# A change to a kernel

A Trainium2 kernel in raw Bass. Each change is traced through the code before it is run; then its result is given, and at the end why.

## The inputs

From the reference program:

~~~python
D_MODEL = 1024
BATCH = 1
SEQ = 256
DEPTH = 2
GRID_W = 64
CTX_LEN = 256
N_HEADS = D_MODEL // 128
HEAD_DIM = 64
V_DIM = 2 * HEAD_DIM
QK_WIDTH = N_HEADS * 2 * HEAD_DIM
V_WIDTH = N_HEADS * V_DIM
F_GROUPS = 4
F_WIDTH = D_MODEL // 2
F_GROUP_DIM = F_WIDTH // F_GROUPS
IN_WIDTH = 2 * QK_WIDTH + V_WIDTH + F_WIDTH
Q_BLOCK = 128
ROPE_THETA = 10000.0
ROPE_AXIS_DIM = HEAD_DIM // 2
ROPE_HALF = ROPE_AXIS_DIM // 2
ATTN_SCALE = HEAD_DIM ** -0.5
N_EXPERTS = 16
N_GROUPS = 4
EXPERTS_PER_GROUP = N_EXPERTS // N_GROUPS
TOP_K = 2
D_EXPERT = D_MODEL // 2
EPS = 1e-6
kernel_name = "hybrid_diffattn_fourier_groupmoe_dit"
_drawn_inputs = setup_inputs
def setup_inputs(seed: int = 0) -> dict:
    key = jax.random.key(seed)
    ks = jax.random.split(key, 24)
    f32 = jnp.float32
    L, D = DEPTH, D_MODEL
    nrm = lambda k, shape, s: jax.random.normal(k, shape, f32) * s
    return {
        "x": nrm(ks[0], (BATCH, SEQ, D), 1.0),
        "c": nrm(ks[1], (BATCH, D), 1.0),
        "ctx": nrm(ks[2], (BATCH, CTX_LEN, D), 1.0),
        "c_ctx": nrm(ks[3], (D,), 1.0),
        "w_ada": nrm(ks[4], (L, D, 6 * D), 0.5 * D ** -0.5),
        "b_ada": nrm(ks[5], (L, 6 * D), 0.02),
        "g_norm1": 1.0 + nrm(ks[6], (L, D), 0.02),
        "w_in": nrm(ks[7], (L, D, IN_WIDTH), D ** -0.5),
        "lam_qk": nrm(ks[8], (L, 4, HEAD_DIM), 0.1),
        "g_subln": 1.0 + nrm(ks[9], (L, V_DIM), 0.02),
        "w_attn_out": nrm(ks[10], (L, V_WIDTH, D), V_WIDTH ** -0.5),
        "w_four_out": nrm(ks[11], (L, F_WIDTH, D), F_WIDTH ** -0.5),
        "w_gate": nrm(ks[12], (L, D, 2 * D), D ** -0.5),
        "b_gate": nrm(ks[13], (L, 2 * D), 0.02),
        "w_out": nrm(ks[14], (L, D, D), D ** -0.5),
        "g_norm2": 1.0 + nrm(ks[15], (L, D), 0.02),
        "w_router": nrm(ks[16], (D, N_EXPERTS), D ** -0.5),
        "b_router": nrm(ks[17], (N_EXPERTS,), 0.01),
        "w_e_gate": nrm(ks[18], (L, N_EXPERTS, D, D_EXPERT), D ** -0.5),
        "w_e_up": nrm(ks[19], (L, N_EXPERTS, D, D_EXPERT), D ** -0.5),
        "w_e_down": nrm(ks[20], (L, N_EXPERTS, D_EXPERT, D), D_EXPERT ** -0.5),
        "g_final": 1.0 + nrm(ks[21], (D,), 0.02),
    }
def setup_inputs(seed=0):
    import zlib
    import numpy as np
    out = dict(_drawn_inputs(seed))
    spreads = {}
    factors = {'g_norm1': 4.028, 'lam_qk': 3.019, 'g_subln': 3.098, 'b_gate': 4.179, 'g_final': 2.75}
    for name, (base, spread) in spreads.items():
        noise = np.random.default_rng([zlib.crc32(name.encode()), seed]).standard_normal(out[name].shape)
        drawn = base * np.exp(spread * noise) if base else spread * noise
        out[name] = __import__('jax').numpy.asarray(drawn.astype(out[name].dtype))
    for name, factor in factors.items():
        out[name] = (out[name] * factor).astype(out[name].dtype)
    return out
~~~

## The kernel

This version passes the check below. Parts that the changes do not touch are left out, as marked.

~~~python
import math
from contextlib import ExitStack
import numpy as np
import concourse.bass as bass
from concourse import mybir
F32 = mybir.dt.float32
F32R = mybir.dt.float32r
I32 = mybir.dt.int32
U32 = mybir.dt.uint32
ACT = mybir.ActivationFunctionType
ALU = mybir.AluOpType
AX = mybir.AxisListType
P = 128
D = 1024
KT = D // P
T = 512
SEQ = 256
# ... lines 18 to 41 left out
CAP = (128, 64)
# ... lines 43 to 99 left out
def build(nc, x, c, ctx_tok, c_ctx, w_ada, b_ada, g_norm1, w_in, lam_qk, g_subln, w_attn_out,
# ... lines 101 to 112 left out
    KB = 1024
# ... lines 114 to 119 left out
    X = view("x_feat", [P, KT, T], F32, rX)
# ... lines 121 to 137 left out
    rinv = view("rinv", [P, T], F32, rQ + 6 * KB)
    xn = view("xn", [P, 2, T], F32, rQ + 8 * KB)
# ... lines 140 to 266 left out
    tile_done = sem("tile_done")
    free_act, free_dve = sem("free_act"), sem("free_dve")
# ... lines 269 to 272 left out
    n_sq, n_squ, n_xn, n_hf, n_hi, n_lo = (sem(f"n_{k}") for k in ("sq", "squ", "xn", "hf", "hi", "lo"))
    norms = {"n1_0": 0, "n2_0": 1, "n1_1": 2, "n2_1": 3}
# ... lines 275 to 297 left out
    col0 = [0, SEQ]
# ... lines 299 to 343 left out
    for i in range(DEPTH):
# ... lines 345 to 363 left out
        add_tile((i, "rb"), "dve")
# ... lines 365 to 395 left out
    def wait_emptied(eng, key):
        eng.wait_ge(*emptied(plan[key]))
# ... lines 398 to 407 left out
        before = exp0[0] // WS if slot(n) < WS else 2 * AG * 4 // AB
# ... lines 409 to 445 left out
    def turned(t, cap):
        return t[:, :, :].rearrange("p (b k) t -> p b k t", k=4)[:, :, :, 0:cap]
    def turned_ps(b0, nb, cap):
        return ps[:, b0:b0 + nb, 0:4 * cap].rearrange("p b (k t) -> p b k t", k=4)
# ... lines 450 to 458 left out
    def _(sp):
# ... lines 460 to 471 left out
        for i in range(DEPTH):
# ... lines 473 to 482 left out
            def weights(n, w, e, it=None):
                for ch in range(4):
                    if w is w_e_down:
                        src = w[i, e, ch * P:(ch + 1) * P, :].rearrange("p (h n) -> p h n", h=2)
                    else:
                        src = w[i, e, CK * ch * P:CK * (ch + 1) * P, :].rearrange("(p k) n -> p k n", k=CK)
                    load(sp, n + ch, src, it, 24)
            if i == 0:
                for e in range(2):
                    weights(nb + 8 * e, w_e_gate, e)
                    weights(nb + 8 * e + 4, w_e_up, e)
                with sp.Fori(0, NE // 2 - 1) as it:
                    for j in range(2):
                        weights(nb + 16 + 12 * j, w_e_down, 2 * it + j, it)
                        weights(nb + 20 + 12 * j, w_e_gate, 2 * it + j + 2, it)
                        weights(nb + 24 + 12 * j, w_e_up, 2 * it + j + 2, it)
                for e in (NE - 2, NE - 1):
                    weights(nb + EXP_CHUNKS * NE - 4 * (NE - e), w_e_down, e)
            else:
                for n, (kind, e, ch) in enumerate(r_stream):
                    if n < RAW:
                        sp.wait_ge(lo_ready, nb - RAW + n + 1)
                    elif n == RAW:
                        sp.wait_ge(w_used, nb)
                    elif n == 16:
                        sp.wait_ge(h_out[i], 16 * len(tiles[i]))
                    elif n >= RING:
                        sp.wait_ge(r_used, n - RING + 1)
                    if kind == "d":
                        src = w_e_down[i, e, ch * P:(ch + 1) * P, :].rearrange("p (h n) -> p h n", h=2)
                    else:
                        src = (w_e_gate if kind == "g" else w_e_up)[i, e, CK * ch * P:CK * (ch + 1) * P, :].rearrange(
                            "(p k) n -> p k n", k=CK)
                    sp.dma_start(r_slot(n), src).then_inc(r_in[n % RING], 16)
            sp.wait_ge(rt_loc[i], 1)
            over = sp.value_load(most[0:1, 0:1], min_val=0, max_val=T)
            nt = len(tiles[i])
            with sp.If(over > CAP[i]):
                if i == 0:
                    sp.wait_ge(lo_ready, exp0[i] + NE * EXP_CHUNKS)
                else:
                    sp.wait_ge(r_used, len(r_stream))
                with sp.Fori(0, NE) as e:
                    first = sp.value_load(starts[0:1, bass.ds(e, 1)], min_val=0, max_val=2 * T)
                    for r in range(nt):
                        k = e * nt + r
                        sp.wait_ge(f_go[i], k + 1)
                        sp.dma_start(xg[:, 0, :], hsort[bass.ds(first + r * P, P), :]).then_inc(f_in[i], 16)
                        for m, w in enumerate((w_e_gate, w_e_up)):
                            sp.dma_start(raw[:, 4 * m:4 * m + 4, :, :].rearrange("p s k n -> p (s k) n"),
                                         w[i, e].rearrange("(k p) n -> p k n", p=P)).then_inc(f_in[i], 16)
                        sp.wait_ge(f_pe[i], k * 4 + 2)
                        sp.dma_start(raw[:, 0:4, :, :].rearrange("p s k n -> p (s k n)").rearrange("p (k n) -> p k n", n=D),
                                     w_e_down[i, e].rearrange("(k p) n -> p k n", p=P)).then_inc(f_dn[i], 16)
                        sp.wait_ge(f_dve[i], k * 5 + 5)
                        sp.dma_start(yrows[i][bass.ds(first + r * P, P), :], ytile[:, 0, :]).then_inc(f_out[i], 16)
                        sp.wait_ge(f_out[i], (k + 1) * 16)
                        sp.sem_inc(f_go[i], 1)
        for t in range(2):
            sp.wait_ge(out_ready, t + 1)
            sp.dma_start(out[0, t * P:(t + 1) * P, :], outt[:, t, :]).then_inc(out_done, 16)
        sp.wait_ge(out_done, 32)
    @block.gpsimd
    def _(pool):
        pool.memset(cond[:, :, :], 0.0).then_inc(filled, 1)
        pool.memset(epst[:, :], EPS).then_inc(filled, 1)
        pool.memset(zrow[:, :], 0.0).then_inc(filled, 1)
        load_vectors(pool, 1)
        pool.dma_start(lamv[:, :, :], lam_qk.rearrange("(a l) m d -> a (l m) d", a=1)
                       .to_broadcast([P, 4 * DEPTH, HD])).then_inc(lam_in, 16)
        pool.dma_start(wr[:, :, :], w_router.rearrange("(k p) n -> p k n", p=P)).then_inc(small_in, 16)
        pool.dma_start(brb[:, :], b_router.rearrange("(a n) -> a n", a=1).to_broadcast([P, NE])).then_inc(small_in, 16)
        pool.wait_ge(filled, 3)
        pool.wait_ge(n_lo, KT)
        for r in range(T // P, ROWS // P):
            pool.dma_start(hsort[r * P:(r + 1) * P, :], zrow[:, :]).then_inc(pad_out, 16)
        for i in range(DEPTH):
            wait_all_emptied(pool, (i, "n1"))
            pool.wait_ge(roped[i], 1)
            pool.dma_start(xkeep, X[:, :, :].rearrange("p k t -> p (k t)")).then_inc(x_kept[i], 16)
# ... lines 563 to 575 stand in the diff
                    if e >= 2:
                        pool.wait_ge(e_xt, NE * i + e - 1)
                    pool.indirect_dma_start(xg[0:cap, e % 2, :], None, hbuf,
                                            bass.IndirectOffsetOnAxis(ap=ids[0:cap, e:e + 1], axis=0),
                                            bounds_check=T - 1, oob_is_err=False).then_inc(e_in[e % 2], 16)
                def store(e):
                    pool.wait_ge(e_ya, NE * i + e + 1)
                    pool.wait_ge(e_yd, NE * i + e + 1)
                    if e:
                        pool.wait_ge(e_out[i][(e - 1) % 2], 16 * ((e + 1) // 2))
                        pool.sem_inc(y_free[i], 1)
                    pool.indirect_dma_start(ybuf, bass.IndirectOffsetOnAxis(ap=row_of[0:cap, e:e + 1], axis=0),
                                            ytile[0:cap, e % 2, :], None,
                                            bounds_check=ROWS - 1, oob_is_err=False).then_inc(e_out[i][e % 2], 16)
                pool.wait_ge(h_out[i], 16 * len(tiles[i]))
                wait_emptied(pool, (i, "ids", 0))
                for e in range(4):
                    fetch(e)
                pool.wait_ge(ids_out, 3)
                pool.wait_ge(rt_loc[i], 1)
                for e in range(NE):
                    store(e)
                    if e + 4 < NE:
                        fetch(e + 4)
                for j in range(2):
                    pool.wait_ge(e_out[i][j], 16 * (NE // 2))
            else:
                def fetch(p):
                    if p >= 2:
                        pool.wait_ge(u_t, NE + p - 1)
                    pool.indirect_dma_start(xg[:, p % 2, :], None, hbuf, bass.IndirectOffsetOnAxis(ap=ids[:, p:p + 1], axis=0),
                                            bounds_check=T - 1, oob_is_err=False).then_inc(u_in[p % 2], 16)
                def store(e):
                    pool.wait_ge(u_y, NE + e + 1)
                    pool.indirect_dma_start(yhalf, bass.IndirectOffsetOnAxis(ap=row_of[:, e:e + 1], axis=0),
                                            ytile1[:, e % 2, :], None,
                                            bounds_check=2 * ROWS - 1, oob_is_err=False).then_inc(e_out[i][e % 2], 16)
                pool.wait_ge(h_out[i], 16 * len(tiles[i]))
                wait_emptied(pool, (i, "ids", 0))
                fetch(0)
                fetch(1)
                wait_emptied(pool, (i, "ids", 3))
                fetch(2)
                pool.wait_ge(rt_loc[i], 1)
                for e in range(NE):
                    store(e)
                    if e % 2 == 0 and e // 2 + 3 < NE // 2:
                        fetch(e // 2 + 3)
                for j in range(2):
                    pool.wait_ge(e_out[i][j], 16 * (NE // 2))
            over = pool.value_load(most[0:1, 0:1], min_val=0, max_val=T)
            with pool.If(over > CAP[i]):
                if i == 0:
                    pool.wait_ge(pad_out, 16 * (ROWS // P - T // P))
                for t in tiles[i]:
                    pool.dma_start(y1[:, t, :], hbuf[t * P:(t + 1) * P, :]).then_inc(f_sort[i], 16)
                pool.wait_ge(f_sort[i], 16 * len(tiles[i]))
                for s in range(2):
                    for t in tiles[i]:
                        pool.indirect_dma_start(hsort, bass.IndirectOffsetOnAxis(ap=loc[:, s, t:t + 1], axis=0),
                                                y1[:, t, :], None).then_inc(f_sort[i], 16)
                pool.wait_ge(f_sort[i], 48 * len(tiles[i]))
                pool.sem_inc(f_go[i], 1)
                pool.wait_ge(f_out[i], 16 * NE * len(tiles[i]))
            for t in tiles[i]:
                for s, dst in enumerate((y1, y2)):
                    pool.indirect_dma_start(dst[:, t, :], None, yrows[i][0:2 * P * len(tiles[i]), :],
                                            bass.IndirectOffsetOnAxis(ap=loc[:, s, t:t + 1], axis=0)).then_inc(y_in[t], 16)
    @block.tensor
    def _(pe):
        def turn_vectors(i, src):
            take_tile(pe, ("vec", i))
            pe.wait_ge(vec_in[i], 16 * 8)
            pe.transpose(bank(("vec", i))[:, 0:V_ROWS], src[0:V_ROWS, :], ident[0:V_ROWS, 0:V_ROWS]).then_inc(tile_done, 1)
        pe.wait_ge(cst_in, 16)
        pe.wait_ge(tok_in, 32)
        for k in range(KT):
            take_tile(pe, ("x0", k))
            for t in range(4):
                m = pe.transpose(bank(("x0", k))[:, t * P:(t + 1) * P], tok0[:, t, k * P:(k + 1) * P], ident)
# ... lines 656 to 679 left out
        def norm_sum(name, key, c0, ks=range(KT)):
            o = KT * norms[name]
            if ks[0] == 0:
                take_tile(pe, key)
            for k in ks:
                pe.wait_ge(n_sq, o + k + 1)
                m = pe.matmul(bank(key)[:, c0:T], ones, sq[:, k % 2, c0:T], start=k == 0, stop=k == KT - 1)
                m.then_inc(n_squ if k < KT - 1 else tile_done, 1)
        def token_sums(i, ks):
            key, o = (i, "n2"), KT * norms[f"n2_{i}"]
# ... lines 690 to 698 left out
            for k in ks:
                pe.wait_ge(n_sq, o + k + 1)
                for t in tiles[i]:
# ... lines 702 to 704 left out
                    m = pe.matmul(sums[:, NE * (t + 1):NE * (t + 2)], X[:, k, tc], wrs[:, k, int(t < 2), :],
                                  start=False, stop=k == KT - 1, skip_group_check=True)
                m.then_inc(n_squ if k < KT - 1 else tile_done, 1)
        def by_weights(n, ch, keys_, c0, moving, chunks):
            pe.wait_ge(lo_ready, n + 1)
            for k in range(CK):
                kt = CK * ch + k
                for ct in range(4):
# ... lines 713 to 715 left out
                    m = product(pe, bank(keys_[ct])[:, c0:T], whi(n)[:, k, wcol], wlo(n)[:, k, wcol],
                                moving[0][:, kt, c0:T], moving[1][:, kt, c0:T], kt == 0, kt == CK * chunks - 1)
# ... lines 718 to 733 left out
        def dft_channels(i):
            for s, g in dft[i]:
# ... lines 736 to 738 left out
                for t in range(2):
                    c0 = s * SEQ + t * P
                    m = pe.matmul(bank(key)[:, t * 2 * P:(t + 1) * 2 * P], FT[:, g, c0:c0 + P], cs(C_CD, 2 * P),
# ... lines 742 to 808 left out
        for i in range(DEPTH):
            c0 = col0[i]
# ... lines 811 to 814 left out
            for (s, ch), n in place_of[i].items():
# ... lines 816 to 824 left out
                if kind == "WF":
                    if ch == 0:
                        wait_emptied(pe, (i, "Z") + dft[i][-1])
                    by_weights(n, ch % 2, [(i, "WF", 0, 4 * (ch // 2) + t) for t in range(4)], c0, (Zhi, Zlo), 2)
                elif kind == "V":
                    by_tokens(n, ch, [(i, "V", s[1], t) for t in range(4)])
                elif kind == "WA":
# ... lines 832 to 835 left out
                    by_weights(n, ch, [(i, "WA", s[1], t) for t in range(4)], c0, (OThi, OTlo), 4)
                elif kind == "WO":
                    if s[1] == 0:
                        pe.wait_ge(m_l[i], CK * (ch + 1))
                    by_weights(n, ch, [(i, "WO", s[1], t) for t in range(4)], c0, (Hhi, Hlo), 4)
                else:
                    if kind == "F":
                        pe.wait_ge(n_lo, KT * i + CK * (ch + 1))
                    by_weights(n, ch, [(i, kind, s[1], t) for t in range(4)], 0 if kind == "QK" and s[1] >= 2 else c0,
# ... lines 845 to 850 left out
            key = (i, "rb")
# ... lines 852 to 855 left out
            def turn_h2(half):
                pe.wait_ge(n_hf, KT * norms[f"n2_{i}"] + 4 * half + 4)
# ... lines 858 to 891 left out
            nb, cb, cap = exp0[i], NE * i, CAP[i]
            def turn_tokens(e, j):
                pe.wait_ge(e_in[j], (8 * cb + 16) + (e - j) * 8)
                pe.wait_ge(e_xl, cb + e)
                for k in range(KT):
                    d0 = (k // CK) * CK * P + k % CK
                    m = pe.transpose(ps[:, 4 + k // 4, (k % 4) * cap:(k % 4 + 1) * cap],
                                     xg[0:cap, j, d0:d0 + CK * P - 1:CK], ident[0:cap, 0:cap])
                m.then_inc(e_xt, 1)
            def into_hidden(n, e, m_, it=None):
# ... lines 902 to 906 left out
                for ch in range(4):
                    pe.wait_ge(lo_ready, scaled(n + ch + 1, it, 24))
                    for k in range(CK):
                        kt = CK * ch + k
                        m = product(pe, ps[0:cap, m_, :], xhi[:, kt, 0:cap], xlo[:, kt, 0:cap], whi(n + ch)[:, k, :],
                                    wlo(n + ch)[:, k, :], kt == 0, kt == KT - 1)
                    m.then_inc(w_used, 1)
            def turn_hidden(e):
                pe.wait_ge(e_he, cb + e + 1)
                for k in range(KE):
                    m = pe.transpose(ps[:, 6, k * cap:(k + 1) * cap], he[0:cap, k * P:(k + 1) * P], ident[0:cap, 0:cap])
                m.then_inc(e_ht, 1)
            def down(n, e, it=None):
# ... lines 920 to 922 left out
                for ch in range(4):
                    pe.wait_ge(lo_ready, scaled(n + ch + 1, it, 24))
                    for half in range(2):
                        m = product(pe, ps[0:cap, 2 + half, :], hehi[:, ch, 0:cap], helo[:, ch, 0:cap], whi(n + ch)[:, half, :],
# ... lines 927 to 973 left out
            def last_rows(k):
                if k:
                    pe.wait_ge(l_c, k)
                for f in range(4 * (k % 2), 4 * (k % 2) + 4):
                    src = (X[:, f, SEQ:SEQ + P], X[:, f, SEQ + P:T], spread(mod[1][:, 40 + f, 0:1], [P, P]),
# ... lines 979 to 1022 left out
            with pe.If(over > CAP[i]):
# ... lines 1024 to 1060 left out
    def _(act):
# ... lines 1062 to 1065 left out
        def norm_squares(name, c0, ready, ks=range(KT)):
            o = KT * norms[name]
            if ks[0] == 0:
                warm(ACT.Sqrt)
            for k in ks:
                wait_emptied(act, ready(k))
                if k >= 2:
                    act.wait_ge(n_squ, o - norms[name] + k - 1)
                act.activation(sq[:, k % 2, c0:T], X[:, k, c0:T], ACT.Square).then_inc(n_sq, 1)
        def norm_rms(name, c0):
            key = norm_tile[name]
            wait_tile(act, key)
            act.activation(std[:, c0:T], bank(key)[:, c0:T], ACT.Sqrt, bias=epst[:, 0:1], scale=1.0 / D).then_inc(free_act, 1)
        def norm_apply(name, c0, scale, bias, split, ks=range(KT)):
            o, os = KT * norms[name], KT * (norms[name] // 2)
            for k in ks:
                act.wait_ge(n_xn, o + k + 1)
# ... lines 1083 to 1085 left out
                for a_, b_, s in [p for p in streams if p[0] >= c0]:
                    kw = {"bias": bias(k, s)} if bias else {}
                    m = act.activation(dst[:, a_:b_], xn[:, k % 2, a_:b_], ACT.Identity, scale=scale(k, s), **kw)
                m.then_inc(n_hf, 1)
                if split:
                    act.wait_ge(n_hf, o + k + 1)
# ... lines 1092 to 1095 left out
        def empty_step(i, s):
            c0, kind = col0[i], s[0]
            if kind in ("WF", "WO"):
                return
            for t in range(4):
                key = (i, kind, s[1], t)
                b = 4 * s[1] + t
                if kind == "WA":
                    act.wait_ge(m_f[i], b + 1)
                    act.activation(Hhi[:, b, c0:T], G[:, b, c0:T], ACT.Copy).then_inc(m_h[i], 1)
                    continue
                wait_tile(act, key)
                if kind == "F":
                    m = act.activation(FT[:, t, c0:T], bank(key)[:, c0:T], ACT.Copy)
                elif kind == "QK":
                    cc = 0 if s[1] >= 2 else c0
# ... lines 1112 to 1116 left out
                else:
# ... lines 1118 to 1120 left out
                    m = act.activation((GA if kind == "GA" else G)[:, b, c0:T], bank(key)[:, c0:T], ACT.Sigmoid,
                                       bias=vec[i][:, off:off + 1])
                m.then_inc(free_act, 1)
        def attention(i):
# ... lines 1125 to 1159 left out
            for h in range(HEADS):
# ... lines 1161 to 1164 left out
                act.activation(ot32[:, h % 2, col0[i]:T], bank(key)[:, col0[i]:T], ACT.Identity,
                               scale=gsub[:, 0:1]).then_inc(free_act, 1)
                wait_emptied(act, key)
                act.activation(OThi[:, h, col0[i]:T], ot32[:, h % 2, col0[i]:T], ACT.Copy).then_inc(ot_h[i], 1)
# ... lines 1169 to 1178 left out
        for k in range(1, KT, 2):
            wait_tile(act, ("x0", k))
            act.activation(X[:, k, :], bank(("x0", k)), ACT.Copy).then_inc(free_act, 1)
# ... lines 1182 to 1192 left out
        for i in range(DEPTH):
# ... lines 1194 to 1204 left out
            for n in range(n0 + 4, exp0[i] + SPL):
# ... lines 1206 to 1218 left out
                if n == place_of[i][(("WO", 1), 3)]:
                    norm_squares(f"n2_{i}", col0[i], lambda k: (i, "WO", 0, k), range(4))
            norm_squares(f"n2_{i}", col0[i], lambda k: (i, "WO", k // 4, k % 4), range(4, KT))
# ... lines 1222 to 1228 left out
            for half in range(2):
                norm_apply(f"n2_{i}", col0[i], lambda k, s: sc2[i][:, k, s:s + 1], lambda k, s: mod[i][:, 24 + k, s:s + 1],
# ... lines 1231 to 1238 left out
            nb, cb, cap = exp0[i], NE * i, CAP[i]
            def tokens_hi(e):
                act.wait_ge(e_xt, cb + e + 1)
                act.activation(turned(xhi, cap), turned_ps(4, 2, cap), ACT.Copy).then_inc(e_xh, 1)
# ... lines 1243 to 1245 left out
            def gated(n, e, it=None, first=False):
# ... lines 1247 to 1249 left out
                act.activation(sg[0:cap, :], ps[0:cap, 0, :], ACT.Silu).then_inc(e_sig, 1)
            def hidden_hi(e):
                act.wait_ge(e_ht, cb + e + 1)
                act.activation(turned(hehi, cap), turned_ps(6, 1, cap), ACT.Copy).then_inc(e_hh, 1)
            def result(n, e, j, it=None):
                act.wait_ge(w_used, scaled(n, it, 24))
                act.wait_ge(y_free[i], e + 1)
                act.activation(ytile[0:cap, j, 0:CW], ps[0:cap, 2, :], ACT.Copy).then_inc(e_ya, 1)
# ... lines 1258 to 1319 left out
            with act.If(over > CAP[i]):
# ... lines 1321 to 1334 left out
    def _(dve):
# ... lines 1336 to 1342 left out
        def norm_inverse(name, c0):
            key = {"n1_0": (0, "n1"), "n2_0": (0, "n2"), "n1_1": (1, "n1"), "n2_1": (1, "n2")}[name]
            wait_emptied(dve, key)
            link(dve.reciprocal(rinv[:, c0:T], std[:, c0:T]))
        def norm(name, c0, split):
            o, os = KT * norms[name], KT * (norms[name] // 2)
            for k in range(KT + 1):
                if k < KT:
                    if k >= 2:
                        dve.wait_ge(n_hf, o + k - 1)
                    dve.tensor_tensor(xn[:, k % 2, c0:T], X[:, k, c0:T], rinv[:, c0:T], ALU.mult).then_inc(n_xn, 1)
                if split and k >= 1:
                    dve.wait_ge(n_hi, os + k)
                    dve.tensor_tensor(Hlo[:, k - 1, :], hf[:, (k - 1) % 2, :], Hhi[:, k - 1, :].bitcast(F32),
                                      ALU.subtract).then_inc(n_lo, 1)
        def adaln(part, i, g0, g1, done):
# ... lines 1359 to 1362 left out
            for ct in range(2):
                for half in range(2):
                    sums = bank(key)[:, ct * P:(ct + 1) * P].rearrange("p (k h g s) -> p h g s k", k=2, h=2, s=2)
                    ins = dve.tensor_reduce(m.rearrange("p (g c) s -> p g c s", c=4)[:, :, 2 * half + ct, :],
                                            sums[:, half, g0:g1, :, :], AX.X, ALU.add)
# ... lines 1368 to 1371 left out
            for sc, blk, g in ((sc1[i], 8, V_G1), (sc2[i], 32, V_G2)):
                if b0 <= blk < b1:
                    link(ins)
                    ins = stt(sc[:, :, :], mod[i][:, blk:blk + 8, :], 1.0,
                              spread(vec[i][:, g:g + 8].unsqueeze(2), [P, KT, 2]), ALU.add, ALU.mult)
            ins.then_inc(done, 1)
        def empty_step(i, s, half=1):
            c0, kind = col0[i], s[0]
            parts = [p for p in streams if p[0] >= c0]
            if kind == "QK":
                for t in range(4):
# ... lines 1383 to 1386 left out
                    link(dve.tensor_tensor(rt[:, t % 2, :], rt[:, t % 2, :], cs(C_RS, SEQ), ALU.mult))
                    link(dve.tensor_tensor(lat, lat, cs(C_RC, SEQ), ALU.mult))
                    dve.tensor_tensor(lat, lat, rt[:, t % 2, :], ALU.add).then_inc(roped[i], 1)
            elif kind == "WF":
                for t in range(4 * half, 4 * half + 4):
# ... lines 1392 to 1394 left out
                    dve.tensor_tensor(G[:, t, c0:T], bank(key)[:, c0:T], G[:, t, c0:T], ALU.mult).then_inc(free_dve, 1)
            elif kind == "WA":
                for t in range(4):
                    b, key = 4 * s[1] + t, (i, "WA", s[1], t)
                    wait_tile(dve, key)
                    ga = GA[:, b, c0:T]
                    dve.tensor_tensor(ga, bank(key)[:, c0:T], ga, ALU.mult).then_inc(free_dve, 1)
                    wait_emptied(dve, key)
                    dve.tensor_tensor(G[:, b, c0:T], G[:, b, c0:T], ga, ALU.add).then_inc(m_f[i], 1)
                for t in range(4):
                    b = 4 * s[1] + t
                    dve.wait_ge(m_h[i], b + 1)
                    dve.tensor_tensor(Hlo[:, b, c0:T], G[:, b, c0:T], Hhi[:, b, c0:T].bitcast(F32),
                                      ALU.subtract).then_inc(m_l[i], 1)
            elif kind == "WO":
                if s[1] == 0:
                    dve.wait_ge(small_in, 32)
                    for st in range(2):
                        ins = dve.tensor_tensor(wrs[:, :, st, :], wr[:, :, :], spread(sc2[i][:, :, st:st + 1], [P, KT, NE]), ALU.mult)
                    link(ins)
                    dve.wait_ge(x_back[i], 16)
                for t in range(4):
                    b, key = 4 * s[1] + t, (i, "WO", s[1], t)
                    wait_tile(dve, key)
                    for a_, b_, cd in parts:
                        m = stt(X[:, b, a_:b_], bank(key)[:, a_:b_], mod[i][:, 16 + b, cd:cd + 1], X[:, b, a_:b_],
                                ALU.mult, ALU.add)
                    m.then_inc(free_dve, 1)
        def attention(i):
            link(dve.tensor_scalar(gsub[:, :], vec[i][:, V_SUB:V_SUB + 1], 1.0 - lam_init[i], None, ALU.mult))
            its = items[i]
            for j in range(len(its) + 3):
                if j < len(its):
                    q, b = its[j][1], j % 2
                    dve.wait_ge(a_s, first_item[i] + j + 1)
                    link(dve.tensor_reduce(amax[:, b, :], ps[:, 2 * b:2 * b + 2, 0:keys(q)], AX.X, ALU.max))
                    dve.tensor_scalar(aneg[:, b, :], amax[:, b, :], -ATT_SCALE, None, ALU.mult).then_inc(a_neg, 1)
                if 1 <= j <= len(its):
# ... lines 1433 to 1436 left out
                    link(stt(arec1[:, b:b + 1], arec[:, r4, 1:2], nlam[:, i:i + 1], asum[:, b, 0:1], ALU.mult, ALU.mult))
# ... lines 1438 to 1440 left out
                    stt(A[:, b, 0:keys(q)], e1, arec1[:, b:b + 1], e0, ALU.mult, ALU.add).then_inc(a_comb, 1)
                t = j - 3
                if t >= 0:
                    h, q = its[t]
                    dve.wait_ge(a_pv, first_item[i] + t + 1)
                    dve.tensor_scalar(O[:, q, h, :], ps[:, 6, 0:P], arec[:, t % 4, 0:1], None,
                                      ALU.mult).then_inc(a_oc, 1)
            tl, c0 = tiles[i], col0[i]
# ... lines 1449 to 1452 left out
            for h in range(HEADS + 2):
                if h < HEADS:
                    oh = O[:, tl[0]:, h, :]
                    dve.tensor_tensor(oh, oh, spread(by_head[:, :, h].unsqueeze(2), [P, len(tl), P]),
                                      ALU.mult).then_inc(o_nrm[i], 1)
                if h >= 2:
                    dve.wait_ge(ot_h[i], h - 1)
                    dve.tensor_tensor(OTlo[:, h - 2, c0:T], ot32[:, h % 2, c0:T], OThi[:, h - 2, c0:T].bitcast(F32),
# ... lines 1461 to 1468 left out
        def token_scores(i):
            t0, c0 = tiles[i][0], col0[i]
# ... lines 1471 to 1473 left out
            link(dve.tensor_tensor(lg[:, t0:, :], sums[:, NE * (t0 + 1):NE * 5].rearrange("p (t e) -> p t e", e=NE),
                                   spread(rstd[:, t0:].unsqueeze(2), [P, 4 - t0, NE]), ALU.mult))
# ... lines 1476 to 1478 left out
            key = (i, "rb")
            wait_tile(dve, key)
            dve.tensor_copy(rinv[:, c0:T], bank(key)[:, c0:T]).then_inc(free_dve, 1)
        def route(i):
# ... lines 1483 to 1488 left out
            def first_max(src, n_, keys_, work, onehot):
                link(dve.tensor_reduce(v(tm), v(src), AX.X, ALU.max))
                link(dve.tensor_tensor(v(work), v(src), row(tm, n_), ALU.is_equal))
                link(dve.tensor_tensor(v(work), v(work), spread(keys_, [P, nt, n_]), ALU.mult))
                link(dve.tensor_reduce(v(tm), v(work), AX.X, ALU.max))
# ... lines 1494 to 1497 left out
            dve.tensor_scalar(asg[:, 4, :], sel[:, 3, :], 0.0, None, ALU.mult)
# ... lines 1499 to 1501 left out
            link(dve.tensor_reduce(v(gsc), v(pr), AX.X, ALU.max))
            first_max(gsc, 4, key_g, geq, ing)
            inb = spread(v(ing).unsqueeze(3), [P, nt, 4, 4])
            link(dve.tensor_scalar(v(geq), v(ing), BIG, -BIG, ALU.mult, ALU.add))
            link(dve.tensor_tensor(g4(msk), s4, inb, ALU.mult))
            link(dve.tensor_tensor(g4(msk), g4(msk), spread(v(geq).unsqueeze(3), [P, nt, 4, 4]), ALU.add))
            first_max(msk, NE, key_e, ta, oh1)
            link(dve.tensor_scalar(v(tb), v(oh1), -BIG, None, ALU.mult))
# ... lines 1510 to 1513 left out
            link(dve.tensor_scalar(v(off), asg[:, t0:4, :], -2.0 * T, 2.0 * T, ALU.mult, ALU.add))
            for s, oh in enumerate((oh1, oh2)):
                link(dve.tensor_tensor(v(ta), v(oh), v(aff), ALU.mult))
                link(dve.tensor_reduce(w12[:, s, t0:], v(ta), AX.X, ALU.add))
            link(dve.tensor_tensor(v(wsum), w12[:, 0, t0:], w12[:, 1, t0:], ALU.add))
            link(dve.reciprocal(v(wsum), v(wsum)))
            for s in range(2):
                link(dve.tensor_tensor(gates[:, s, t0:], w12[:, s, t0:], v(wsum), ALU.mult))
        def experts_tokens(i):
# ... lines 1523 to 1529 left out
            cap = CAP[i]
            chosen = pick if i == 0 else pick1
            iota = spread(cs(C_IOTA, cap).unsqueeze(1).unsqueeze(1), [P, nt, 4, cap])
            def picks(g):
                ex = slice(4 * g, 4 * g + 4)
                dve.tensor_tensor(chosen[:, t0:, ex, :], spread(mrank[:, t0:, ex].unsqueeze(3), [P, nt, 4, cap]), iota,
# ... lines 1536 to 1551 left out
        def later_picks(g):
            iota = spread(cs(C_IOTA, P).unsqueeze(1).unsqueeze(1), [P, 4, 4, P])
            ex = slice(4 * g, 4 * g + 4)
            dve.tensor_tensor(pick[:, :, ex, :], spread(mrank[:, :, ex].unsqueeze(3), [P, 4, 4, P]), iota,
                              ALU.is_equal).then_inc(picked, 1)
        def later_ids(g):
            dve.wait_ge(ids_done, g)
            dve.tensor_scalar(ids[:, 4 * g:4 * g + 4], ps[:, 7, 0:8:2], float(FAR), None, ALU.add).then_inc(ids_out, 1)
        def places(i):
            t0, nt = tiles[i][0], len(tiles[i])
            v = lambda t_: t_[:, t0:]
            count = rank[:, 4, :]
            link(dve.tensor_reduce(most_f[:, :], count, AX.X, ALU.max))
            link(dve.tensor_copy(cum[:, 0, :], count))
            for m_, sh in enumerate((1, 2, 4, 8)):
                a_, b_ = cum[:, m_ % 2, :], cum[:, (m_ + 1) % 2, :]
                link(dve.tensor_copy(b_[:, 0:sh], a_[:, 0:sh]))
                link(dve.tensor_tensor(b_[:, sh:NE], a_[:, sh:NE], a_[:, 0:NE - sh], ALU.add))
            link(dve.tensor_tensor(start_f[:, :], cum[:, 0, :], count, ALU.subtract))
            link(dve.tensor_tensor(v(pos), rank[:, t0:4, :], spread(start_f[:, :].unsqueeze(1), [P, nt, NE]), ALU.add))
            for s, oh in enumerate((oh1, oh2)):
                link(dve.tensor_tensor(v(ta), v(oh), v(pos), ALU.mult))
                link(dve.tensor_reduce(loc_f[:, s, t0:], v(ta), AX.X, ALU.add))
            slot_of = C_ROW if i == 0 else C_SLOT
            link(dve.tensor_scalar(past[:, :], count, cst[:, slot_of:slot_of + 1], 4.0 * FAR, ALU.is_le, ALU.mult))
            if i == 0:
                stt(row_of[:, :], start_f[:, :], cst[:, C_ROW:C_ROW + 1], past[:, :], ALU.add, ALU.add)
            else:
                link(stt(past[:, :], start_f[:, :], 2.0, past[:, :], ALU.mult, ALU.add))
                dve.tensor_scalar(row_of[:, :], past[:, :], cst[:, C_ROW2:C_ROW2 + 1], None, ALU.add)
            dve.tensor_copy(loc[:, :, t0:], loc_f[:, :, t0:])
            dve.tensor_copy(starts[:, :], start_f[:, :])
            dve.tensor_copy(most[:, :], most_f[:, :]).then_inc(rt_loc[i], 1)
        def empty_vectors(i):
            wait_tile(dve, ("vec", i))
            dve.tensor_copy(vec[i][:, :], bank(("vec", i))[:, 0:V_ROWS]).then_inc(free_dve, 1)
        for k in range(0, KT, 2):
            wait_tile(dve, ("x0", k))
            dve.tensor_copy(X[:, k, :], bank(("x0", k))).then_inc(free_dve, 1)
        empty_vectors(0)
        wait_emptied(dve, ("vec", 0))
        dve.wait_ge(cond_sig, 1)
        dve.wait_ge(filled, 3)
        dve.tensor_tensor(cond[:, :, C0:C0 + 2].rearrange("p k s -> p s k"), csig[:, :].rearrange("p (s k) -> p s k", s=2),
                          vec[0][:, V_C:V_C + 16].rearrange("p (s k) -> p s k", s=2), ALU.mult).then_inc(cond_ready, 1)
        norm_inverse("n1_0", 0)
        for ch in range(4):
            split_lo(dve, ch)
        dve.wait_ge(lam_in, 16)
        pairs = lamv[:, :, :].rearrange("p (a b) d -> p a b d", b=2)
        link(dve.tensor_tensor(lprod[:, :, :], pairs[:, :, 0, :], pairs[:, :, 1, :], ALU.mult))
        dve.tensor_reduce(lsum[:, :], lprod[:, :, :], AX.X, ALU.add).then_inc(lam_s, 1)
        dve.wait_ge(lam_e, 1)
        link(dve.tensor_tensor(nlam[:, :], lexp[:, 1::2], lexp[:, 0::2], ALU.subtract))
        for i in range(DEPTH):
            link(dve.tensor_scalar(nlam[:, i:i + 1], nlam[:, i:i + 1], -lam_init[i], None, ALU.add))
        adaln(0, 0, 0, 4, mod_a)
        for i in range(DEPTH):
            n0 = mix0[i]
            if i:
                for ch in range(4):
                    split_lo(dve, n0 + ch)
                norm_inverse(f"n1_{i}", 0)
            norm(f"n1_{i}", 0, True)
            if i == 0:
                empty_vectors(1)
            at_chunk = {n: sc for sc, n in place_of[i].items()}
            for n in range(n0 + 4, exp0[i] + SPL):
                s, ch = at_chunk.get(n - SPL, (None, 0))
                if ch == 3:
                    empty_step(i, s)
                elif ch == 1 and s == ("WF", 0):
                    empty_step(i, s, 0)
                if n - 3 == place_of[i][(("GF", 1), 0)]:
                    dft_tokens(i)
                if n - SPL == place_of[i][(("WA", 0), 0)]:
                    attention(i)
                for s_, part in ADA_TURN.items():
                    if i == 0 and n - SPL == place_of[0][(s_, 0)]:
                        adaln(part, part - 1, 0 if part == 2 else 4, AG, mod_b)
# ... lines 1632 to 1637 stand in the diff
            def tokens_lo(e):
                dve.wait_ge(e_xh, cb + e + 1)
                dve.tensor_tensor(turned(xlo, cap), turned_ps(4, 2, cap), turned(xhi, cap).bitcast(F32), ALU.subtract).then_inc(e_xl, 1)
            def splits(n, count, it=None):
                for ch in range(count):
                    split_lo(dve, n + ch, it, 24)
            def hidden(n, e, it=None):
                dve.wait_ge(w_used, scaled(n, it, 24))
                dve.wait_ge(e_sig, cb + e + 1)
                dve.tensor_tensor(he[0:cap, :], ps[0:cap, 1, :], sg[0:cap, :], ALU.mult).then_inc(e_he, 1)
            def hidden_lo(e):
                dve.wait_ge(e_hh, cb + e + 1)
                dve.tensor_tensor(turned(helo, cap), turned_ps(6, 1, cap), turned(hehi, cap).bitcast(F32), ALU.subtract).then_inc(e_hl, 1)
            def result(n, e, j, it=None):
                dve.wait_ge(w_used, scaled(n, it, 24))
                dve.wait_ge(y_free[i], e + 1)
                dve.tensor_copy(ytile[0:cap, j, CW:D], ps[0:cap, 3, :]).then_inc(e_yd, 1)
            def tokens_b(p):
                dve.wait_ge(u_t, NE + p + 1)
                if p >= 2:
                    dve.wait_ge(r_used, r_done("u", 2 * p - 3))
                dve.tensor_copy(xT1[:, p % 2, 4:8, :].rearrange("p k t -> p (k t)"), ps[:, 6, :]).then_inc(u_xb, 1)
            def hidden1(e):
                dve.wait_ge(r_used, r_done("u", e))
                dve.wait_ge(u_sg, NE + e + 1)
                if e >= 2:
                    dve.wait_ge(u_ht, NE + e - 1)
                dve.tensor_tensor(he1[:, e % 2, :], ps[:, 1, 0:DE // 2], sg1[:, e % 2, :], ALU.mult).then_inc(u_he, 1)
            def hidden_copy(e):
                dve.wait_ge(u_ht, NE + e + 1)
                if e >= 2:
                    dve.wait_ge(r_used, r_done("d", e - 2))
                dve.tensor_copy(heT1[:, e % 2, :, :].rearrange("p c t -> p (c t)"), ps[:, 2, 0:2 * P]).then_inc(u_hc, 1)
            if i == 0:
                tokens_lo(0)
                splits(nb + 4, 2)
                later_picks(1)
                splits(nb + 6, 2)
                places(i)
                later_ids(1)
                later_picks(2)
                splits(nb + 8, 4)
                later_ids(2)
                tokens_lo(1)
                later_picks(3)
                hidden(nb + 8, 0)
                splits(nb + 12, 2)
                later_ids(3)
                splits(nb + 14, 2)
                with dve.Fori(0, NE // 2 - 1) as it:
                    for j in range(2):
                        n = nb + 16 + 12 * j
                        splits(n, 4, it)
                        hidden_lo(2 * it + j)
                        splits(n + 4, 4, it)
                        hidden(n, 2 * it + 1 + j, it)
                        tokens_lo(2 * it + 2 + j)
                        splits(n + 8, 3, it)
                        result(n + 4, 2 * it + j, j, it)
                        splits(n + 11, 1, it)
                n = nb + NE * EXP_CHUNKS - 8
                splits(n, 4)
                hidden_lo(NE - 2)
                splits(n + 4, 4)
                hidden(n, NE - 1)
                result(n + 4, NE - 2, 0)
                hidden_lo(NE - 1)
                result(n + 8, NE - 1, 1)
            else:
                tokens_b(0)
                places(i)
                for e in range(NE):
                    if e:
                        hidden_copy(e - 1)
                    hidden1(e)
                    if e % 2 and e < NE - 1:
                        tokens_b((e + 1) // 2)
                hidden_copy(NE - 1)
            over = dve.value_load(most[0:1, 0:1], min_val=0, max_val=T)
            with dve.If(over > CAP[i]):
                with dve.Fori(0, NE * len(tiles[i])) as r:
# ... lines 1719 to 1722 left out
                    dve.tensor_tensor(fgu[:, :], ps[:, 0, :], fsg[:, :], ALU.mult).then_inc(f_dve[i], 1)
                    dve.wait_ge(f_dve[i], r * 5 + 2)
                    dve.tensor_tensor(fhe[:, :], ps[:, 1, :], fgu[:, :], ALU.mult).then_inc(f_dve[i], 1)
# ... lines 1726 to 1731 left out
            for t in tiles[i]:
                dve.wait_ge(y_in[t], 32 * (i + 1 if t >= 2 else 1))
                link(dve.tensor_scalar(y1[:, t, :], y1[:, t, :], gates[:, 0, t:t + 1], None, ALU.mult))
                stt(y2[:, t, :], y2[:, t, :], gates[:, 1, t:t + 1], y1[:, t, :], ALU.mult, ALU.add).then_inc(y_sum[i], 1)
            parts = [p for p in streams if p[0] >= col0[i]]
            for k in range(KT):
                key = (i, "yT", k)
                wait_tile(dve, key)
                for a_, b_, cd in parts:
                    m = stt(X[:, k, a_:b_], bank(key)[:, a_:b_], mod[i][:, 40 + k, cd:cd + 1], X[:, k, a_:b_],
                            ALU.mult, ALU.add)
                m.then_inc(free_dve, 1)
        dve.wait_ge(l_c, KT)
        for t in range(2):
            z = y2[:, 2 + t, :]
            dve.wait_ge(z_first, t + 1)
            link(stt(z, z, gates[:, 1, 2 + t:3 + t], y1[:, 2 + t, :], ALU.mult, ALU.add))
            link(dve.tensor_tensor(z, z, token_major[:, 2, :], ALU.mult))
            dve.tensor_tensor(z, z, token_major[:, t, :], ALU.add).then_inc(z_sum, 1)
        for t in range(2):
            dve.wait_ge(z_std, t + 1)
            link(dve.reciprocal(zss[:, 2, t:t + 1], zss[:, 1, t:t + 1]))
            stt(outt[:, t, :], y2[:, 2 + t, :], zss[:, 2, t:t + 1], token_major[:, 3, :], ALU.mult, ALU.mult).then_inc(out_ready, 1)
# ... lines 1755 to 1773 left out
~~~

## The check

Each version is built for the chip and then run in the instruction-level simulator with its race detector on. The run must end, and the outputs must be finite and agree with the reference within bounds. A version can fail by a data race, a semaphore race, a deadlock, NaN or inf, wrong values, a read of memory that it has not written, or a refusal by the build. The simulator fills memory that was never written with NaN and refuses most reads of bytes that still belong to an earlier tile.

## Change 1, to the kernel above

~~~diff
--- before.py
+++ after.py
@@ -563,13 +563,7 @@
             pool.wait_ge(x_kept[i], 16)
             pool.wait_ge(a_oc, first_item[i] + len(items[i]))
             pool.dma_start(X[:, :, :].rearrange("p k t -> p (k t)"), xkeep).then_inc(x_back[i], 16)
-            cap, c0 = CAP[i], col0[i]
-            wait_emptied(pool, (i, "rb"))
-            o = KT * norms[f"n2_{i}"]
-            for k in range(KT):
-                if k >= 2:
-                    pool.wait_ge(n_hf, o + k - 1)
-                pool.tensor_tensor(xn[:, k % 2, c0:T], X[:, k, c0:T], rinv[:, c0:T], ALU.mult).then_inc(n_xn, 1)
+            cap = CAP[i]
             if i == 0:
                 pool.sem_inc(y_free[i], 2)
                 def fetch(e):
@@ -1632,6 +1626,7 @@
                 if n < exp0[i]:
                     split_lo(dve, n)
             token_scores(i)
+            norm(f"n2_{i}", col0[i], False)
             route(i)
             experts_tokens(i)
             nb, cb, cap = exp0[i], NE * i, CAP[i]
~~~

### Trace

1. Hunk by hunk.
 - Hunk 1 (gpsimd block) drops `c0`, `wait_emptied(pool, (i, "rb"))`, and the eight `pool.tensor_tensor(xn..., X..., rinv..., ALU.mult).then_inc(n_xn, 1)` with their `n_hf` waits. `cap = CAP[i]` stays.
 - Hunk 2 (vector block) adds `norm(f"n2_{i}", col0[i], False)` between `token_scores(i)` and `route(i)`. It touches `xn`, `X`, `rinv`, `n_xn` and `n_hf`.

2. Names and counts. Does gpsimd still use `c0` or `o` in the printed lines that follow? `fetch`, `store` and the overflow branch use `cap`, `ids`, `loc` and `t`, but neither dropped name. In `norm`, `o = KT * norms[name]` gives 8 for n2_0 and 24 for n2_1. With `split` False, k=8 emits nothing, so `n_xn` rises by 8 per call as before. ACT waits `act.wait_ge(n_xn, o + k + 1)`: 9 for the first tile of n2_0, 16 for the last. After n1_0 has given 8, the vector loop supplies 9 to 16. The count closes.

3. Ring of two `xn` slots. For k=0 and 1 there is no wait. For k=2 the wait is `n_hf >= 8+1 = 9`, ACT having read slot 0 for k=0. For k=7 it is `n_hf >= 14`, given once k=5 has been read from slot 1. These are the numbers the dropped gpsimd loop had, so the slot reuse inside the call is right.

4. Legality. `xn`, `X` and `rinv` are F32 SBUF views over 128 partitions, and a multiply with two SBUF tensor inputs is legal on the Vector engine. Both inputs start at partition 0, so the quadrant rule is not touched. No space is added.

5. Who writes `X` before k=0? `empty_step` for "WO" writes `X[:, b, ...]` with `m.then_inc(free_dve, 1)`. ACT waits `wait_emptied(act, ready(k))` before each square, PE sums the squares into the n2 tile, and the printed score matmuls read `X` too. The vector queue then passes `wait_tile(dve, key)` for `(i, "rb")` in `token_scores`. The rest of the path from the norm sums to that tile is in lines left out, but that wait stands after the scores were consumed, so no fault in `X` shows.

6. Who writes `rinv` before k=0? The end of `token_scores` is:
 `wait_tile(dve, key)`
 `dve.tensor_copy(rinv[:, c0:T], bank(key)[:, c0:T]).then_inc(free_dve, 1)`
 The next vector instruction is now k=0 of `norm`:
 `dve.tensor_tensor(xn[:, 0, c0:T], X[:, 0, c0:T], rinv[:, c0:T], ALU.mult)`.
 Is anything between them? At k=0 the guard `if k >= 2` skips the `n_hf` wait. The copy is not wrapped in `link(...)`. `norm` itself has no wait on `free_dve`; in the n1 use, `norm_inverse` ends with `link(dve.reciprocal(rinv...))`, which stands in that place. For n2 the fence was `wait_emptied(pool, (i, "rb"))`, whose key is the tile that the `free_dve` increment on this copy empties, and hunk 1 deletes it without a vector counterpart.

7. Does queue order on the Vector engine suffice? The Trainium skill's VectorE page says that the DRAIN does not make a same-engine read-after-write safe, with stale tails measured when an op reads what the preceding one wrote; on the chip a semaphore or one intervening DVE op each remove the stale read. Here the reader follows the writer directly, over the same range: columns 0 to 511 in layer 0. The kernel agrees elsewhere: in "WA", the multiply into `ga` increments `free_dve` and `wait_emptied(dve, key)` stands before the add that reads `ga`. So the k=0 read of `rinv` is unordered with the copy's write. k=1 has no wait either. At k=2 the `n_hf` wait follows ACT's use of `xn` for k=0, which came from the racing multiply.

8. Could the run hang before that? k=2 needs ACT to finish `norm_apply` for k=0, whose prior waits in lines 1083 to 1085 are left out. `route(i)` now waits behind k=7, which needs six tiles applied. The printed `turn_h2` waits only on `n_hf` at its head; the lines between the halves are left out, so a cycle is not shown. Even if one existed, multiplies k=0 and k=1 issue before any of those waits. Whether `route` scratch overlaps `xn` also rests on unseen view lines.

9. Weighing. Counts, slots and operand rules hold. The unfenced `rinv` copy followed by the k=0 multiply is present on every schedule and is met in layer 0, before any possible later stall. The race detector should report this pair as a data race.

Verdict before the run: it fails with a data race (chance of passing: 4 in 100).

### Result

The version failed with a data race.

~~~text
RaceCondition: Single-core race (core 0)
READ(rinv_71) without proper synchronization with prior op WRITE(rinv_71) which is DVE instruction #448, but this READ is only synchronized with DVE instructions through #447.
Prior Instruction I-11697 : DVE TensorCopy wait:S[tile_done]>=91 out=[dt.float32@rinv_71_set:[[512, 128], [1, 512]]] in=[dt.float32@ps_set+1024:[[4096, 128], [1, 512]]]  update:S[free_dve]++1
Current Instruction I-11698 : DVE TensorTensor out=[dt.float32@xn_72_set:[[1024, 128], [1, 512]]] in=[dt.float32@x_feat_53_set:[[4096, 128], [1, 512]], dt.float32@rinv_71_set:[[512, 128], [1, 512]]] op=AluOpType.mult  update:S[n_xn]++1
~~~

## Trying a fix

Steps 6 and 7 found it: instruction #448, I-11697, is the unlinked `tensor_copy` into `rinv`; I-11698 is `norm`'s k=0 multiply, synchronised only through #447. The deleted fence `wait_emptied(pool, (i, "rb"))` needs its vector counterpart, directly before the new `norm` call.

~~~diff
--- before.py
+++ after.py
@@ -1627,4 +1627,5 @@
                     split_lo(dve, n)
             token_scores(i)
+            wait_emptied(dve, (i, "rb"))
             norm(f"n2_{i}", col0[i], False)
             route(i)
~~~

The copy's `free_dve` increment is the one that empties `(i, "rb")`, so the new wait holds k=0 until `rinv` has landed, and the increment precedes the wait in the same queue. Neither semaphore counts nor space change. The remaining risk is a cycle hidden so far: `route` now follows k=7, which needs `n_hf` progress through left-out ACT and PE lines. The printed waits show none, so a pass is likely. Chance of passing: 88 in 100.

The patched version passed the check.

The run confirms that the wait cures the fault and that the stall the forecast named as its remaining risk, which rested partly on left-out lines, does not occur; the patched version was not run on a chip. The wait adds no order beyond what the pair needs, and the whole change is kept. The end of `token_scores` would serve equally.

## Why change 1 failed

The rule is on the Trainium skill's VectorE page: issue order and the DRAIN do not make a same-engine read-after-write safe; a semaphore does. Before the change, the gpsimd wait on the emptied tile protected the read. Harm on a chip is unclear: the page measured a `[P,1]` scalar operand and a read of only the tail just written, not a read of the whole range from its first column.

The trace in hindsight. The forecast before the change's run was right, by the real cause; steps 6 and 7 decided it. Recounted, `n_xn` goes from 9 to 16 in layer 0, and the `n_hf` waits are 9 at k=2 and 14 at k=7, after six tiles. Step 7 leans on "stale tails measured" for a read of the whole range, which the page did not measure; the race does not depend on it. Steps 5 and 8 rested partly on left-out lines. The patched version keeps `norm` before `route(i)` and passes, so in the simulator it settles the doubts about a stall, about `X` and about scratch over `xn`. Step 8 named the stall only as possible.

To carry over. When work moves from another engine onto the Vector engine and that engine produces its input, check that the removed cross-engine wait is replaced by a wait or an explicit drain before the first read. Queue order on the Vector engine does not order a read after the preceding write.
